# A change to a kernel

A Trainium2 kernel in Tile for eight cores. Each change is traced through the code before it is run; then its result is given, and at the end why.

## The inputs

From the reference program:

~~~python
D_MODEL = 1024
BATCH = 1
SEQ = 1024
DEPTH = 1
HEAD_DIM = 64
A_HEADS = 8
A_KV = 2
A_REP = A_HEADS // A_KV
A_WINDOW = 128
A_BLOCK = 128
B_HEADS = 8
B_KV = 2
B_REP = B_HEADS // B_KV
CMP_LEN = 32
CMP_STRIDE = 16
CMP_HIDDEN = 256
SEL_BLOCK = 64
SEL_TOPN = 16
SEL_Q_CHUNK = 64
B_WINDOW = 512
B_WIN_BLOCK = 128
N_BUCKETS = 32
MAX_EXACT = 16
MAX_DIST = 128
TOTAL_HEADS = A_HEADS + B_HEADS
N_GROUPS = 4
EXPERTS_PER_GROUP = 8
N_EXPERTS = N_GROUPS * EXPERTS_PER_GROUP
TOP_K_IN_GROUP = 2
EXPERT_FF = 512
MOE_BLOCK = 128
RMS_EPS = 1e-5
NEG = -1e30
FORCE = 1e9
A_QW = A_HEADS * HEAD_DIM
A_KVW = A_KV * HEAD_DIM
B_QW = B_HEADS * HEAD_DIM
B_KVW = B_KV * HEAD_DIM
IN_SIZES = (A_QW, A_KVW, A_KVW, B_QW, B_KVW, B_KVW, B_KVW, B_KVW, B_KVW, B_KVW, 3 * B_HEADS, 2 * D_MODEL)
IN_COLS = sum(IN_SIZES)
kernel_name = "hybrid_swa_sink_nsa_hier_moe"
_drawn_inputs = setup_float32
def setup_float32(seed: int = 0) -> dict:
    key = jax.random.key(0)
    keys = iter(jax.random.split(key, 24))
    nrm = lambda shape, scale: jax.random.normal(next(keys), shape, jnp.float32) * scale
    L = DEPTH
    return {
        "x": nrm((BATCH, SEQ, D_MODEL), 1.0),
        "rel_bias": nrm((N_BUCKETS, TOTAL_HEADS), 0.5),
        "norm_mix": 1.0 + nrm((L, D_MODEL), 0.1),
        "w_in": nrm((L, D_MODEL, IN_COLS), D_MODEL ** -0.5),
        "a_sinks": nrm((L, A_HEADS), 0.5),
        "cmp_pos_k": nrm((L, CMP_LEN, HEAD_DIM), 0.5),
        "cmp_w1_k": nrm((L, CMP_LEN * HEAD_DIM, CMP_HIDDEN), (CMP_LEN * HEAD_DIM) ** -0.5),
        "cmp_w2_k": nrm((L, CMP_HIDDEN, HEAD_DIM), CMP_HIDDEN ** -0.5),
        "cmp_pos_v": nrm((L, CMP_LEN, HEAD_DIM), 0.5),
        "cmp_w1_v": nrm((L, CMP_LEN * HEAD_DIM, CMP_HIDDEN), (CMP_LEN * HEAD_DIM) ** -0.5),
        "cmp_w2_v": nrm((L, CMP_HIDDEN, HEAD_DIM), CMP_HIDDEN ** -0.5),
        "w_br_a": nrm((L, A_QW, D_MODEL), A_QW ** -0.5),
        "w_br_b": nrm((L, B_QW, D_MODEL), B_QW ** -0.5),
        "w_out": nrm((L, D_MODEL, D_MODEL), D_MODEL ** -0.5),
        "norm_ffn": 1.0 + nrm((L, D_MODEL), 0.1),
        "w_group": nrm((L, D_MODEL, N_GROUPS), D_MODEL ** -0.5),
        "b_group": nrm((L, N_GROUPS), 0.01),
        "w_expert": nrm((L, D_MODEL, N_EXPERTS), D_MODEL ** -0.5),
        "b_expert": nrm((L, N_EXPERTS), 0.01),
        "w1": nrm((L, N_EXPERTS, D_MODEL, EXPERT_FF), D_MODEL ** -0.5),
        "w3": nrm((L, N_EXPERTS, D_MODEL, EXPERT_FF), D_MODEL ** -0.5),
        "w2": nrm((L, N_EXPERTS, EXPERT_FF, D_MODEL), EXPERT_FF ** -0.5),
        "norm_final": 1.0 + nrm((D_MODEL,), 0.1),
    }
def setup_float32(seed=0):
    import zlib
    import numpy as np
    out = dict(_drawn_inputs(seed))
    spreads = {}
    factors = {'a_sinks': 6.97, 'b_group': 3.968, 'b_expert': 4.384}
    for name, (base, spread) in spreads.items():
        noise = np.random.default_rng([zlib.crc32(name.encode()), seed]).standard_normal(out[name].shape)
        drawn = base * np.exp(spread * noise) if base else spread * noise
        out[name] = __import__('jax').numpy.asarray(drawn.astype(out[name].dtype))
    for name, factor in factors.items():
        out[name] = (out[name] * factor).astype(out[name].dtype)
    return out
def setup_inputs():
    return {k: jnp.asarray(v).astype(jnp.bfloat16) for k, v in setup_float32(0).items()}
~~~

## The kernel

This version passes the check below. Parts that the changes do not touch are left out, as marked.

~~~python
import math
import ml_dtypes
import numpy as np
import concourse.bass as bass
from concourse import mybir
from concourse.libnrt import PhysicalAddress, get_dma_mask_from_physical, logical_to_physical_core_id
BF = mybir.dt.bfloat16
F32 = mybir.dt.float32
I32 = mybir.dt.int32
U32 = mybir.dt.uint32
ALU = mybir.AluOpType
ACTF = mybir.ActivationFunctionType
AX = mybir.AxisListType
GROUPS = [list(range(8))]
NEG = -1e30
EPS = 1e-5
S = 1024
D = 1024
P = 128
DBG = False
def input_shard_spec():
    ax = ("core_a", "core_b", "hbm")
    return {
        "w1": (None, ax, None, None),
        "w3": (None, ax, None, None),
        "w2": (None, ax, None, None),
    }
def _bf(a):
    return np.ascontiguousarray(np.asarray(a, np.float32).astype(ml_dtypes.bfloat16))
def _bucket(n):
    n = np.maximum(n, 0)
    nf = np.maximum(n, 1).astype(np.float32)
    large = 16 + (np.log(nf / np.float32(16)) / np.float32(math.log(8.0)) * 16).astype(np.int32)
    large = np.minimum(large, 31)
    return np.where(n < 16, n, large)
def _constants():
# ... lines 37 to 59 left out
    c["iota"] = np.tile(np.arange(128, dtype=np.float32), (128, 1))
    c["iotab"] = _bf(np.tile(np.arange(128), (128, 1)))
# ... lines 62 to 68 left out
def kernel(tc, ins, outs):
    nc = tc.nc
    V, A, G, T, Y = nc.vector, nc.scalar, nc.gpsimd, nc.tensor, nc.sync
# ... lines 72 to 74 left out
    pid = nc.partition_id()
    consts = _constants()
    cd = {k: nc.inline_tensor(v, name="cst_" + k) for k, v in consts.items()}
    def dump(name, ap):
        if DBG:
            t = nc.dram_tensor("dbg_" + name, list(ap.shape), ap.dtype)
            Y.dma_start(out=t.ap() if hasattr(t, "ap") and callable(t.ap) else t[:], in_=ap)
    def bcast_row(src_row, n):
        return src_row.partition_broadcast(P)
    from contextlib import ExitStack
    with ExitStack() as top:
# ... lines 86 to 97 left out
        E = mybir.EngineType
# ... lines 99 to 103 left out
        zt = hold.tile([P, D], BF, name="zt")
        V.memset(zt[:], 0.0)
        xts = [xp.tile([P, D], BF, name="xt", bufs=8) for _ in range(8)]
        def load_x(i):
            Y.dma_start(out=xts[i][:], in_=x[0, i * P:(i + 1) * P, :])
        ident = hold.tile([P, P], BF, name="ident")
        relh = cp.tile([33, 2], BF, name="relh")
        V.memset(relh[:], 1.0)
        distoh = cp.tile([33, 768], BF, name="distoh")
        wKV = ap_.tile([P, 8, 128], BF, name="wKV")
        wQ = ap_.tile([P, 8, 128], BF, name="wQ")
        wG = ap_.tile([P, 8, 3], BF, name="wG")
        gnorm = cp.tile([8, P], BF, name="gnorm")
        gcolf = cp.tile([P, 8], F32, name="gcolf")
        g8col = cp.tile([P, 8], F32, name="g8col")
        mhalf = hold.tile([P, 8], F32, name="mhalf")
        V.memset(mhalf[:], -0.5)
        mhalf2 = cp.tile([P, 1], F32, name="mhalf2")
        onesm = hold.tile([P, P], BF, name="onesm")
        V.memset(onesm[:], 1.0)
        wrb = hold.tile([P, 8, 40], BF, name="wrb")
        V.memset(wrb[:], 0.0)
        rb_b = hold.tile([P, 40], BF, name="rb_b")
        V.memset(rb_b[:], NEG)
        def wcols(w, c0, col, n):
            Y.dma_start(out=w[:, :, c0:c0 + n], in_=w_in[0, :, bass.ds(col, n)].rearrange("(k p) c -> p k c", p=P))
        load_x(0)
        Y.dma_start(out=ident[:], in_=cd["ident"][:, :])
        load_x(1)
        Y.dma_start(out=gnorm[:], in_=ins["norm_mix"][0, :].rearrange("(k p) -> k p", p=P))
        A.activation(out=mhalf2[:], in_=mhalf[:, 0:1], func=ACTF.Square)
# ... lines 135 to 141 left out
        Y.dma_start(out=distoh[:], in_=cd["dist"][:, 768:1536])
        load_x(4)
        identf = hold.tile([P, P], F32, name="identf")
        Y.dma_start(out=identf[:], in_=cd["identf"][:, :])
        for i in range(5, 8):
            load_x(i)
        br = cp.tile([2, 2, 384], BF, name="br")
        scr = nc.dram_tensor("bias_rows", [2, 384], BF)
# ... lines 150 to 153 left out
        ccol_b = cp.tile([P, 1], BF, name="ccol_b")
        sink_b = cp.tile([P, 1], BF, name="sink_b")
        Y.dma_start(out=ccol_b[:], in_=ins["rel_bias"][31, bass.ds(pid + 8, 1)].partition_broadcast(P))
        Y.dma_start(out=sink_b[:], in_=ins["a_sinks"][0, bass.ds(pid, 1)].partition_broadcast(P))
        flip = cp.tile([P, P], BF, name="flip")
        m4 = cp.tile([P, P], BF, name="m4")
        posn = cp.tile([32, 128], BF, name="posn")
        cw2k = cp.tile([P, 2, 64], BF, name="cw2k")
        cw2v = cp.tile([P, 2, 64], BF, name="cw2v")
        mc = cp.tile([P, 512], BF, name="mc")
        Y.dma_start(out=flip[:], in_=cd["flip"][:, :])
        Y.dma_start(out=m4[:], in_=cd["m4"][:, :])
        Y.dma_start(out=posn[:, 0:64], in_=ins["cmp_pos_k"][0])
        Y.dma_start(out=posn[:, 64:128], in_=ins["cmp_pos_v"][0])
        Y.dma_start(out=cw2k[:], in_=ins["cmp_w2_k"][0].rearrange("(m p) d -> p m d", p=P))
        Y.dma_start(out=cw2v[:], in_=ins["cmp_w2_v"][0].rearrange("(m p) d -> p m d", p=P))
        Y.dma_start(out=mc[:], in_=cd["mc"][:, :])
        xres = hp.tile([P, D], BF, name="xres")
        gffn = hold.tile([P, D], BF, name="gffn")
        gfin = hold.tile([P, D], BF, name="gfin")
        iota = hold.tile([P, P], F32, name="iota")
        iotab = hold.tile([P, P], BF, name="iotab")
        tri = hold.tile([P, P], BF, name="tri")
        tok = hold.tile([P, 8, 4, 5], BF, name="tok")
        slotc = hold.tile([P, 2], F32, name="slotc")
# ... lines 179 to 192 left out
        wmg = ap_.tile([P, 8, 256], BF, name="wmg")
        dgs = ap_.tile([P, 8, P], F32, name="dgs", tag="big1")
        part = nc.dram_tensor("moe_part", [S + P, D], BF)
        hn_all = nc.dram_tensor("hn_all", [S, D], BF)
        w1s, w3s, w2s = {}, {}, {}
        nbank = [0]
        def bank(shape, dt):
            nbank[0] += 1
            if nbank[0] % 2:
                return psT.tile(shape, dt, name="st", tag="st")
            return psO.tile(shape, dt, name="ot", tag="ot")
        pw = psS.tile([P, 1024], F32, name="sp")
        def warm(n):
            for _ in range(n):
                T.matmul(pw[:, 0:512], lhsT=zt[:, 0:P], rhs=zt[:, 0:512], start=True, stop=True)
        xT = ap_.tile([P, 8, S], BF, name="xT", tag="big0")
        ss = ap_.tile([P, 8], F32, name="ss")
        rstd = ap_.tile([P, 8], F32, name="rstd")
        hrstd = ap_.tile([P, 8], F32, name="hrstd")
        rrow = ap_.tile([P, S], F32, name="rrow")
        rps = psS.tile([P, 1024], F32, name="sp")
        onesf = cp.tile([P, P], F32, name="onesf")
        V.memset(onesf[:], 1.0)
        junk2 = hold.tile([P, D], BF, name="junk2")
        junk3 = gffn
        def square(i):
            A.activation(out=junk2[:], in_=xts[i][:], func=ACTF.Square, scale=1.0 / 32.0, accum_out=ss[:, i:i + 1])
        def square_v(i):
            V.scalar_tensor_tensor(out=junk3[:], in0=xts[i][:], scalar=1.0 / 1024.0, in1=xts[i][:], op0=ALU.mult, op1=ALU.mult, accum_out=ss[:, i:i + 1])
        def root(i, n):
            V.tensor_scalar(out=rstd[:, i:i + n], in0=ss[:, i:i + n], scalar1=EPS, scalar2=None, op0=ALU.add)
            G.tensor_tensor(out=rstd[:, i:i + n], in0=rstd[:, i:i + n], in1=mhalf[:, 0:n], op=ALU.pow)
        def spread(i, eng):
            dg = dgs[:, i, :]
            eng.tensor_scalar(out=dg, in0=identf[:], scalar1=rstd[:, i:i + 1], scalar2=None, op0=ALU.mult)
            T.matmul(rps[:, i * P:(i + 1) * P], lhsT=onesf[:], rhs=dg, start=True, stop=True)
        tps = {}
        def turn(i):
            tps[i] = bank([P, 8, P], BF)
            for k in range(8):
                T.transpose(out=tps[i][:, k, :], in_=xts[i][:, k * P:(k + 1) * P], identity=ident[:])
        def keep(i, eng):
            (A.copy if eng is A else V.tensor_copy)(out=xT[:, :, i * P:(i + 1) * P], in_=tps[i][:])
        qA = ap_.tile([P, S], BF, name="qA")
        qB = ap_.tile([P, S], BF, name="qB")
        kA = ap_.tile([P, S], BF, name="kA")
        kS = ap_.tile([P, S], BF, name="kS")
        kW = ap_.tile([P, S], BF, name="kW")
        kcm = ap_.tile([64, 64], BF, name="kcm")
        vcm = ap_.tile([P, P], BF, name="vcm")
        V.memset(vcm[:], 0.0)
        vA = ap_.tile([P, 8, 64], BF, name="vA")
        vS = ap_.tile([P, 8, 64], BF, name="vS")
        vW = ap_.tile([P, 8, 64], BF, name="vW")
        gate = ap_.tile([P, 8, 3], F32, name="gate")
        kck = ap_.tile([P, S + 32], BF, name="kck")
        kcv = ap_.tile([P, S + 32], BF, name="kcv")
        pay = ap_.tile([P, 1024], BF, name="pay")
        recv = wp.tile([P, 8, 1024], BF, name="recv", tag="late")
        ccol = cp.tile([P, 1], F32, name="ccol")
        sinkc = cp.tile([P, 1], F32, name="sinkc")
        nsink = cp.tile([P, 1], F32, name="nsink")
        btile = cp.tile([P, 2, 256], BF, name="btile")
        hid = ap_.tile([P, 4, 64], BF, name="hid")
        V.memset(hid[:, :, 63:64], 0.0)
        def gain(w, c0, c1):
            G.tensor_tensor(out=w[:, :, c0:c1], in0=w[:, :, c0:c1], in1=(g8col if w is wQ else gcolf)[:].unsqueeze(2).to_broadcast([P, 8, c1 - c0]), op=ALU.mult)
        def project(h, w, pp=None, ks=range(8)):
            pp = bank([P, 512], F32) if pp is None else pp
            for k in ks:
                T.matmul(pp[:], lhsT=w[:, k, :], rhs=xT[:, k, h * 512:(h + 1) * 512], start=(k == 0), stop=(k == 7))
            return pp
        def keep_rows(dst, pp, lo, n, h):
            V.tensor_tensor(out=dst, in0=pp[lo:lo + n, :], in1=rrow[lo:lo + n, h * 512:(h + 1) * 512], op=ALU.mult)
        def project_t(h, w, m):
            pv = bank([P, 512], F32)
            for i in range(4):
                for k in range(8):
                    T.matmul(pv[:, i * m:i * m + m], lhsT=xT[:, k, (4 * h + i) * P:(4 * h + i + 1) * P], rhs=w[:, k, :], start=(k == 0), stop=(k == 7))
            return pv[:, 0:4 * m].rearrange("p (i c) -> p i c", c=m)
        def keep_t(dst, pv, h, m):
            V.tensor_tensor(out=dst, in0=pv, in1=rstd[:, 4 * h:4 * h + 4].unsqueeze(2).to_broadcast([P, 4, m]), op=ALU.mult)
# ... lines 275 to 283 left out
        T.transpose(out=gp[:], in_=gnorm[:], identity=ident[0:8, 0:8])
        V.tensor_copy(out=gcolf[:], in_=gp[:])
        keep(1, V)
        V.tensor_scalar(out=g8col[:], in0=gcolf[:], scalar1=0.125, scalar2=None, op0=ALU.mult)
# ... lines 288 to 324 left out
        A.copy(out=rrow[:, 0:512], in_=rps[:, 0:512])
        A.copy(out=rrow[:, 512:1024], in_=rps[:, 512:1024])
# ... lines 327 to 329 left out
        Y.dma_start(out=wmg[:], in_=w_in[0, :, bass.ds(pid * 256 + 2072, 256)].rearrange("(k p) c -> p k c", p=P))
# ... lines 331 to 337 left out
        with tc.collective(replica_groups=GROUPS, shared_outs=[recv[:]], sems=1, stream="kv") as cc:
            inc = cc.remote_dma_broadcast_einops(recv[:], pay[:], remote_sem=cc.sems[0], repeat="R p f -> S p R f")
            cc.wait_inc(cc.sems[0], inc, acquire=[recv[:]])
        def release(dst, src):
            G.tensor_copy(out=dst, in_=src)
        cw1 = ap_.tile([P, 2, 16, 256], BF, name="cw1", tag="big1")
        release(cw1[0:1, 0, 0, 0:1], pay[0:1, 0:1])
        release(cw1[0:1, 1, 0, 0:1], pay[0:1, 0:1])
        Y.dma_start(out=cw1[:, 0], in_=ins["cmp_w1_k"][0].rearrange("(l p) h -> p l h", p=P))
        Y.dma_start(out=cw1[:, 1], in_=ins["cmp_w1_v"][0].rearrange("(l p) h -> p l h", p=P))
# ... lines 348 to 355 left out
        V.tensor_scalar(out=hrstd[:], in0=rstd[:], scalar1=0.5, scalar2=None, op0=ALU.mult)
        V.tensor_copy(out=ccol[:], in_=ccol_b[:])
        V.tensor_copy(out=sinkc[:], in_=sink_b[:])
        V.tensor_scalar(out=nsink[:], in0=sinkc[:], scalar1=-1.0, scalar2=None, op0=ALU.mult)
        V.tensor_scalar(out=qB[64:65, :], in0=kS[64:65, :], scalar1=ccol[64:65, :], scalar2=None, op0=ALU.mult)
        A.activation(out=gate[:], in_=gate[:], func=ACTF.Tanh, scale=0.5)
        V.tensor_scalar(out=gate[:], in0=gate[:], scalar1=1.0, scalar2=0.5, op0=ALU.add, op1=ALU.mult)
        pt = bank([P, 512], BF)
        T.transpose(out=pt[:, 0:32], in_=posn[:], identity=ident[0:32, 0:32])
# ... lines 365 to 367 left out
        mgs = hp.tile([P, 8, 256], BF, name="mgs")
        tg = hp.tile([P, 2048], BF, name="tg")
        def merge_gate(c):
            pg = bank([P, 512], F32)
            for ii in range(2):
                for k in range(8):
                    T.matmul(pg[:, ii * 256:(ii + 1) * 256], lhsT=xT[:, k, (2 * c + ii) * P:(2 * c + ii + 1) * P], rhs=wmg[:, k, :], start=(k == 0), stop=(k == 7))
            for ii in range(2):
                A.activation(out=mgs[:, 2 * c + ii, :], in_=pg[:, ii * 256:(ii + 1) * 256], func=ACTF.Tanh, scale=hrstd[:, 2 * c + ii:2 * c + ii + 1])
# ... lines 377 to 380 left out
        for e in range(3):
            w1s[e] = wp.tile([P, 8, 512], BF, name=f"w1_{e}")
            w3s[e] = wp.tile([P, 8, 512], BF, name=f"w3_{e}")
        def load_w(e, which, src):
            t = (w1s, w2s, w3s)[which - 1][e]
            release(t[0:1, 0, 0:1], src)
            Y.dma_start(out=t[:, :, :], in_=ins[f"w{which}"][0, e].rearrange("(k p) f -> p k f", p=P))
# ... lines 388 to 390 left out
        def slot(kd):
            return bass.ds(grp * 4 + kd, 1)
        def turn_values(kd, v):
            pt = psT.tile([P, 8, 64], BF, name="st", tag="st")
            for i in range(8):
                T.transpose(out=pt[:, i, :], in_=recv[0:64, slot(kd), i * P:(i + 1) * P], identity=ident[0:64, 0:64])
            V.tensor_copy(out=v[:], in_=pt[:])
        csl = slot(1)
        V.tensor_copy(out=kA[0:64, :], in_=recv[64:128, slot(0), :])
        A.copy(out=kck[0:64, 0:1024], in_=recv[64:128, csl, :])
        V.tensor_copy(out=kck[64:128, 0:1023], in_=recv[64:128, csl, 1:1024])
        V.tensor_copy(out=kcv[0:64, 0:1024], in_=recv[0:64, csl, :])
        V.tensor_copy(out=kcv[64:128, 0:1023], in_=recv[0:64, csl, 1:1024])
        G.tensor_copy(out=kS[0:64, :], in_=recv[64:128, slot(2), :])
        G.tensor_copy(out=kW[0:64, :], in_=recv[64:128, slot(3), :])
        w2p = wp.tile([P, 2, 4, D], BF, name="w2p", tag="late")
        w2s[0], w2s[1] = w2p[:, 0], w2p[:, 1]
        osend = hp.tile([P, 8, P], BF, name="osend")
        orecv = hp.tile([P, 2, 8, 64], BF, name="orecv")
        den = ap_.tile([P, 8, 3], F32, name="den")
        neg = ap_.tile([P, 8, 3], F32, name="neg")
        denA = ap_.tile([P, 8], F32, name="denA")
        negA = ap_.tile([P, 8], F32, name="negA")
        es_a = ap_.tile([P, 8], F32, name="es_a")
        def near(sp, c, n, i, q, k, hh):
            b0 = i + 1 - n // P
            T.matmul(sp[:, c:c + n], lhsT=flip[:], rhs=btile[:, hh, 256 - n:256], start=True, stop=False)
            T.matmul(sp[:, c:c + n], lhsT=q[0:64, i * P:(i + 1) * P], rhs=k[0:64, b0 * P:b0 * P + n], start=False, stop=True)
        oA = psO.tile([P, 8, 64], F32, name="ot", tag="ot")
        def a_scores(g):
            sp = psS.tile([P, 1024], F32, name="sp")
# ... lines 422 to 431 left out
            pr = pTp.tile([P, 1024], BF, name="prc", bufs=2)
# ... lines 433 to 437 left out
        def a_values(g, pr):
            pt = psT.tile([P, 8, P], BF, name="st", tag="st")
            lo = 0 if g else 1
            for b in range(lo, 8):
                T.transpose(out=pt[:, b, :], in_=pr[:, b * P:(b + 1) * P], identity=ident[:])
            pT = pTp.tile([P, 8, P], BF, name="pT", bufs=3)
            V.tensor_copy(out=pT[:, lo:8], in_=pt[:, lo:8])
            for ii in range(4):
                i = 4 * g + ii
                if i:
                    T.matmul(oA[:, i, :], lhsT=pT[:, 2 * ii, :], rhs=vA[:, i - 1, :], start=True, stop=False)
                T.matmul(oA[:, i, :], lhsT=pT[:, 2 * ii + 1, :], rhs=vA[:, i, :], start=(i == 0), stop=True)
        def a_end():
            A.activation(out=es_a[:], in_=negA[:], func=ACTF.Exp, bias=sinkc[:])
            V.tensor_tensor(out=denA[:], in0=denA[:], in1=es_a[:], op=ALU.add)
            V.reciprocal(out=denA[:], in_=denA[:])
            V.tensor_tensor(out=osend[:, :, 0:64], in0=oA[:], in1=denA[:].unsqueeze(2).to_broadcast([P, 8, 64]), op=ALU.mult)
        xh = ap_.tile([P, 4, 63], F32, name="xh")
        x2 = ap_.tile([P, 4, 63], F32, name="x2")
        bcol = ap_.tile([P, 4], F32, name="bcol")
        phs = {}
        def compress(kv):
            t = kcv if kv else kck
            ph = phs[kv] = psT.tile([P, 2, 65], F32, name="st", tag="st")
            for m in range(2):
                for l in range(16):
                    T.matmul(ph[:, m, :], lhsT=cw1[:, kv, l, m * 128:(m + 1) * 128], rhs=t[:, 2 * l:2 * l + 1025:16],
                             start=(l == 0), stop=(l == 15), skip_group_check=True)
            c = slice(2 * kv, 2 * kv + 2)
            V.tensor_copy(out=bcol[:, c], in_=ph[:, :, 64])
            V.tensor_tensor(out=xh[:, c, :], in0=ph[:, :, 0:63], in1=bcol[:, c].unsqueeze(2).to_broadcast([P, 2, 63]), op=ALU.add)
        def gelu2():
            V.tensor_tensor(out=x2[:], in0=xh[:], in1=xh[:], op=ALU.mult)
            V.tensor_scalar(out=x2[:], in0=x2[:], scalar1=0.044715, scalar2=1.0, op0=ALU.mult, op1=ALU.add)
            V.tensor_tensor(out=x2[:], in0=x2[:], in1=xh[:], op=ALU.mult)
            A.activation(out=x2[:], in_=x2[:], func=ACTF.Tanh, scale=math.sqrt(2.0 / math.pi))
        def gelu2_end():
            V.scalar_tensor_tensor(out=hid[:, :, 0:63], in0=x2[:], scalar=1.0, in1=xh[:], op0=ALU.add, op1=ALU.mult)
            pk = psT.tile([P, 512], F32, name="st", tag="st")
            for m in range(2):
                T.matmul(pk[0:64, 0:64], lhsT=cw2k[:, m, :], rhs=hid[:, m, :], start=(m == 0), stop=(m == 1))
            for m in range(2):
                T.matmul(pk[0:64, 64:128], lhsT=hid[:, 2 + m, :], rhs=cw2v[:, m, :], start=(m == 0), stop=(m == 1))
            V.tensor_scalar(out=kcm[:], in0=pk[0:64, 0:64], scalar1=0.5, scalar2=None, op0=ALU.mult)
            for half in range(2):
                A.activation(out=vcm[half * 64:half * 64 + 64, half * 64:half * 64 + 64], in_=pk[0:64, 64:128], func=ACTF.Copy, scale=0.5)
        pcT = ap_.tile([P, 4, P], BF, name="pcT")
        sc = ap_.tile([P, 8, 64], F32, name="sc")
        pcs = ap_.tile([P, 8, 64], BF, name="pcs")
        def compressed_scores():
            sp = psS.tile([P, 1024], F32, name="sp")
            T.matmul(sp[:, 0:512], lhsT=ident[:], rhs=mc[:], start=True, stop=False, skip_group_check=True)
            for i in range(8):
                T.matmul(sp[:, i * 64:(i + 1) * 64], lhsT=qB[0:64, i * P:(i + 1) * P], rhs=kcm[:], start=False, stop=(i == 7), skip_group_check=True)
            s3 = sp[:, 0:512].rearrange("p (i n) -> p i n", n=64)
            V.tensor_reduce(out=neg[:, :, 0], in_=s3, axis=AX.X, op=ALU.max, negate=True)
            V.tensor_scalar(out=neg[:, :, 0], in0=neg[:, :, 0], scalar1=1e20, scalar2=None, op0=ALU.min)
            V.tensor_tensor(out=sc[:], in0=s3, in1=neg[:, :, 0:1].to_broadcast([P, 8, 64]), op=ALU.add)
            A.activation(out=pcs[:], in_=sc[:], func=ACTF.Exp)
        def compressed_turn():
            V.tensor_reduce(out=den[:, :, 0], in_=pcs[:], axis=AX.X, op=ALU.add)
            V.tensor_scalar(out=den[:, :, 0], in0=den[:, :, 0], scalar1=1e-30, scalar2=None, op0=ALU.max)
            pt = psT.tile([P, 4, P], BF, name="st", tag="st")
            for c in range(4):
                T.transpose(out=pt[:, c, :], in_=pcs[:, 2 * c:2 * c + 2, :].rearrange("p i n -> p (i n)"), identity=ident[:])
            A.copy(out=pcT[:], in_=pt[:])
        def score_mm(i, k, wb, edge):
            jlo = max(0, i - wb)
            sp = psS.tile([P, 1024], F32, name="sp")
# ... lines 507 to 522 left out
        def score_exp(i, spc, bi):
            sp, col, blocks = spc
            ng = neg[:, i, bi:bi + 1]
            V.tensor_reduce(out=ng, in_=sp[:, 0:col], axis=AX.X, op=ALU.max, negate=True)
            pr = pTp.tile([P, 1024 if bi == 1 else 640], BF, name="prc" if bi == 1 else "pr", bufs=2)
            A.activation(out=pr[:, 0:col], in_=sp[:, 0:col], func=ACTF.Exp, bias=ng, accum_out=den[:, i, bi:bi + 1])
            return pr, blocks
        def turn_probs(pr, blocks):
            pt = psT.tile([P, 8, P], BF, name="st", tag="st")
            for b in range(len(blocks)):
                T.transpose(out=pt[:, b, :], in_=pr[:, b * P:(b + 1) * P], identity=ident[:])
            return pt
        def keep_probs(pt, blocks, eng):
            pT = pTp.tile([P, 8, P], BF, name="pT", bufs=3)
            (A.copy if eng is A else V.tensor_copy)(out=pT[:, 0:len(blocks)], in_=pt[:, 0:len(blocks)])
            return pT
        def values(o, pT, blocks, v):
            for n, j in enumerate(blocks):
                T.matmul(o, lhsT=pT[:, n, :], rhs=v[:, j, :], start=(n == 0), stop=(n == len(blocks) - 1))
        obs = {}
        def b_end(pi):
            i = 2 * pi
            T.matmul(obs[pi][:, :, 0, :], lhsT=pcT[:, pi, :], rhs=vcm[:].rearrange("p (a d) -> p a d", a=2), start=True, stop=True)
            r = ap_.tile([P, 2, 3], F32, name="rg", bufs=2)
            V.reciprocal(out=r[:], in_=den[:, i:i + 2, :])
            V.tensor_tensor(out=r[:], in0=r[:], in1=gate[:, i:i + 2, :], op=ALU.mult)
            ac = ap_.tile([P, 2, 3, 64], F32, name="ac", bufs=2)
            V.tensor_tensor(out=ac[:], in0=obs[pi][:], in1=r[:].unsqueeze(3).to_broadcast([P, 2, 3, 64]), op=ALU.mult)
            eng = V if pi == 3 else G
            eng.tensor_tensor(out=ac[:, :, 0, :], in0=ac[:, :, 0, :], in1=ac[:, :, 1, :], op=ALU.add)
            eng.tensor_tensor(out=osend[:, i:i + 2, 64:128], in0=ac[:, :, 0, :], in1=ac[:, :, 2, :], op=ALU.add)
        p0 = a_scores(0)
        turn_values(0, vA)
        compress(0)
        p1 = a_scores(1)
        turn_values(2, vS)
        turn_values(3, vW)
        a_values(0, p0)
        compress(1)
        gelu2()
        a_values(1, p1)
        wbr = ap_.tile([P, 8, D], BF, name="wbr", tag="big0")
        wout = ap_.tile([P, 8, D], BF, name="wout", tag="big1")
# ... lines 566 to 568 left out
        def load_m(t, k0, nm, r0, src):
            release(t[0:1, k0, 0:1], src)
            Y.dma_start(out=t[:, k0:k0 + 4, :], in_=ins[nm][0, r0:r0 + 512].rearrange("(k p) c -> p k c", p=P))
        ps_ = pw_ = None
        for i in range(9):
            if i < 8:
                s_sp = score_mm(i, kS, 7, False)
                if i == 0:
                    gelu2_end()
            if i:
                tS = turn_probs(*ps_)
            if i < 8:
# ... lines 581 to 583 left out
                if i < 2:
                    load_w(0, 1 + 2 * i, den[0:1, i, 1:2])
                else:
                    steps[i](den[0:1, i, 1:2])
            if i:
                kS_ = keep_probs(tS, ps_[1], V)
            if i < 8:
                w_sp = score_mm(i, kW, 4, True)
            if i:
                tW = turn_probs(*pw_)
                kW_ = keep_probs(tW, pw_[1], A if i in (4, 5, 6, 7) else V)
            if i < 8:
                w_pr = score_exp(i, w_sp, 2)
# ... lines 597 to 600 left out
            if i:
                pi = (i - 1) // 2
                if i % 2:
                    obs[pi] = psO.tile([P, 2, 3, 64], F32, name="ot", tag="ot")
# ... lines 605 to 610 left out
            if i == 1:
                with tc.collective(replica_groups=GROUPS, shared_outs=[tg[:]], sems=1, stream="mg") as cc:
                    inc = cc.remote_dma_broadcast_einops(tg[:].rearrange("p (r f) -> p r f", r=8), mgs[:], remote_sem=cc.sems[0], rearrange="R p S f -> S p R f")
                    cc.wait_inc(cc.sems[0], inc, acquire=[tg[:]])
            ps_, pw_ = s_pr, w_pr
        dump("osend", osend[:].rearrange("p a b -> p (a b)"))
        with tc.collective(replica_groups=GROUPS, shared_outs=[orecv[:]], sems=1) as cc:
            inc = cc.remote_dma_broadcast_einops(orecv[:], osend[:].rearrange("p s (a f) -> p s a f", a=2), remote_sem=cc.sems[0], rearrange="R p S a f -> S p a R f")
            cc.wait_inc(cc.sems[0], inc, acquire=[orecv[:]])
        ordered.close()
        for which, e in ((1, 2), (3, 2)):
            load_w(e, which, orecv[0:1, 0, 0, 0:1])
        load_w(0, 2, orecv[0:1, 0, 0, 0:1])
        oT = hp.tile([P, 2, 4, P], BF, name="oT")
        for ab in range(2):
            pt = bank([P, 4, P], BF)
            for c in range(4):
                T.transpose(out=pt[:, c, :], in_=orecv[:, ab, 2 * c:2 * c + 2, :].rearrange("p r f -> p (r f)"), identity=ident[:])
            (A.copy if ab else V.tensor_copy)(out=oT[:, ab], in_=pt[:])
        merT = hp.tile([P, 8, P], BF, name="merT")
        ya = psS.tile([P, 1024], F32, name="sp")
        yb = psS.tile([P, 1024], F32, name="sp")
        for c in range(2):
            cs = slice(c * 512, (c + 1) * 512)
            for k in range(4):
                T.matmul(ya[:, cs], lhsT=oT[:, 0, k, :], rhs=wbr[:, k, cs], start=(k == 0), stop=(k == 3))
            for k in range(4):
                T.matmul(yb[:, cs], lhsT=oT[:, 1, k, :], rhs=wbr[:, 4 + k, cs], start=(k == 0), stop=(k == 3))
            ma = hp.tile([P, 512], F32, name="ma")
            mb = hp.tile([P, 512], F32, name="mb")
            mer = hp.tile([P, 512], BF, name="mer", bufs=2)
            V.scalar_tensor_tensor(out=ma[:], in0=tg[:, cs], scalar=1.0, in1=ya[:, cs], op0=ALU.add, op1=ALU.mult)
            V.scalar_tensor_tensor(out=mb[:], in0=tg[:, 1024 + c * 512:1536 + c * 512], scalar=1.0, in1=yb[:, cs], op0=ALU.add, op1=ALU.mult)
            V.tensor_tensor(out=mer[:], in0=ma[:], in1=mb[:], op=ALU.add)
            pt = bank([P, 4, P], BF)
            for k in range(4):
                T.transpose(out=pt[:, k, :], in_=mer[:, k * P:(k + 1) * P], identity=ident[:])
            A.copy(out=merT[:, c * 4:c * 4 + 4, :], in_=pt[:])
        hres = hold.tile([P, D], F32, name="hres")
        hg = hold.tile([P, D], F32, name="hg")
        st2 = hold.tile([P, 8], F32, name="st2")
        for c in range(2):
            cs = slice(c * 512, (c + 1) * 512)
            mo = bank([P, 512], F32)
            for k in range(8):
                T.matmul(mo[:], lhsT=merT[:, k, :], rhs=wout[:, k, cs], start=(k == 0), stop=(k == 7))
            V.scalar_tensor_tensor(out=hres[:, cs], in0=mo[:], scalar=0.5, in1=xres[:, cs], op0=ALU.mult, op1=ALU.add)
            A.activation(out=junk2[:, cs], in_=hres[:, cs], func=ACTF.Square, scale=1.0 / 32.0, accum_out=st2[:, c:c + 1])
            V.tensor_tensor(out=hg[:, cs], in0=hres[:, cs], in1=gffn[:, cs], op=ALU.mult)
        dump("hres", hres[:])
        G.tensor_tensor(out=st2[:, 2:3], in0=st2[:, 0:1], in1=st2[:, 1:2], op=ALU.add)
        G.tensor_scalar(out=st2[:, 2:3], in0=st2[:, 2:3], scalar1=EPS, scalar2=None, op0=ALU.add)
        G.tensor_tensor(out=st2[:, 2:3], in0=st2[:, 2:3], in1=mhalf[:, 0:1], op=ALU.pow)
        es1.close()
        mp = top.enter_context(tc.sbuf_pool(name="moe", bufs=1, reuse_waits="tile"))
        ps = top.enter_context(tc.psum_pool(name="ps_m", bufs=1))
        hnb = mp.tile([P, D], BF, name="hnb")
        fin = mp.tile([P, 8, D], BF, name="fin")
        V.tensor_scalar(out=hnb[:, 0:512], in0=hg[:, 0:512], scalar1=st2[:, 2:3], scalar2=None, op0=ALU.mult)
        A.activation(out=hnb[:, 512:1024], in_=hg[:, 512:1024], func=ACTF.Copy, scale=st2[:, 2:3])
        with tc.collective(replica_groups=GROUPS, shared_outs=[hn_all[:, :]], sems=1, stream="hn") as cc:
            inc = cc.remote_dma_broadcast_einops(hn_all[:, :], hnb[:], remote_sem=cc.sems[0], repeat="R p f -> S (R p) f")
            cc.wait_inc(cc.sems[0], inc, acquire=[hn_all[:, :]])
        for e in range(2, 4):
            w2s[e] = mp.tile([P, 4, D], BF, name=f"w2_{e}")
        w1s[3] = mp.tile([P, 8, 512], BF, name="w1_3")
        w3s[3] = mp.tile([P, 8, 512], BF, name="w3_3")
        wr = mp.tile([P, 8, 40], F32, name="wr")
        G.tensor_copy(out=wr[:], in_=wrb[:])
        rbias = mp.tile([P, 40], F32, name="rbias")
        G.tensor_copy(out=rbias[:], in_=rb_b[:])
        hnT = mp.tile([P, 8, P], F32, name="hnT")
        for hh in range(2):
            pt = ps.tile([P, 4, P], F32, name="pb", bufs=2)
            for c in range(4):
                T.transpose(out=pt[:, c, :], in_=hg[:, (hh * 4 + c) * P:(hh * 4 + c + 1) * P], identity=identf[:])
            (V.tensor_copy if hh else A.copy)(out=hnT[:, hh * 4:hh * 4 + 4, :], in_=pt[:])
        pl = ps.tile([P, 512], F32, name="pb", bufs=2)
        for k in range(8):
            T.matmul(pl[:, 0:40], lhsT=hnT[:, k, :], rhs=wr[:, k, :], start=(k == 0), stop=(k == 7))
        lg = mp.tile([P, 40], F32, name="lg")
        V.scalar_tensor_tensor(out=lg[:], in0=pl[:, 0:40], scalar=st2[:, 2:3], in1=rbias[:], op0=ALU.mult, op1=ALU.add)
        g8 = mp.tile([P, 8], F32, name="g8")
        gi8 = mp.tile([P, 8], U32, name="gi8")
        gif = mp.tile([P, 1], F32, name="gif")
        rs = mp.tile([P, 8], F32, name="rs")
        ge = mp.tile([P, 4], F32, name="ge")
        V.max(out=g8[:], in_=lg[:, 0:8])
        V.max_index(out=gi8[:], in_max=g8[:], in_values=lg[:, 0:8])
        V.tensor_copy(out=gif[:], in_=gi8[:, 0:1])
        V.tensor_scalar(out=rs[:, 0:1], in0=g8[:, 0:1], scalar1=-1.0, scalar2=None, op0=ALU.mult)
        A.activation(out=ge[:], in_=lg[:, 0:4], func=ACTF.Exp, bias=rs[:, 0:1], accum_out=rs[:, 1:2])
        gm = mp.tile([P, 4], F32, name="gm")
        V.tensor_scalar(out=gm[:], in0=iota[:, 0:4], scalar1=gif[:], scalar2=NEG, op0=ALU.not_equal, op1=ALU.mult)
        em = mp.tile([P, 32], F32, name="em")
        V.tensor_tensor(out=em[:].rearrange("p (g e) -> p g e", e=8), in0=lg[:, 8:40].rearrange("p (g e) -> p g e", e=8),
                        in1=gm[:].unsqueeze(2).to_broadcast([P, 4, 8]), op=ALU.add)
        e8 = mp.tile([P, 8], F32, name="e8")
        ei8 = mp.tile([P, 8], U32, name="ei8")
        eif = mp.tile([P, 2], F32, name="eif")
        V.max(out=e8[:], in_=em[:])
        V.max_index(out=ei8[:], in_max=e8[:], in_values=em[:])
        V.tensor_copy(out=eif[:], in_=ei8[:, 0:2])
        V.tensor_tensor(out=rs[:, 2:3], in0=e8[:, 1:2], in1=e8[:, 0:1], op=ALU.subtract)
        A.activation(out=rs[:, 3:4], in_=rs[:, 2:3], func=ACTF.Exp)
        V.scalar_tensor_tensor(out=rs[:, 4:5], in0=rs[:, 3:4], scalar=1.0, in1=rs[:, 1:2], op0=ALU.add, op1=ALU.mult)
        V.reciprocal(out=rs[:, 5:6], in_=rs[:, 4:5])
        V.tensor_tensor(out=rs[:, 6:7], in0=rs[:, 5:6], in1=rs[:, 3:4], op=ALU.mult)
        wmine = mp.tile([P, 2, 32], F32, name="wmine")
        wall = mp.tile([P, 8, 2, 32], F32, name="wall")
        w2nd = mp.tile([P, 2, 32], F32, name="w2nd")
        V.tensor_scalar(out=wmine[:, 1, :], in0=iota[:, 0:32], scalar1=eif[:, 0:1], scalar2=None, op0=ALU.is_equal)
        V.tensor_scalar(out=w2nd[:, 1, :], in0=iota[:, 0:32], scalar1=eif[:, 1:2], scalar2=None, op0=ALU.is_equal)
        V.tensor_scalar(out=w2nd[:, 0, :], in0=w2nd[:, 1, :], scalar1=rs[:, 6:7], scalar2=None, op0=ALU.mult)
        V.scalar_tensor_tensor(out=wmine[:, 0, :], in0=wmine[:, 1, :], scalar=rs[:, 5:6], in1=w2nd[:, 0, :], op0=ALU.mult, op1=ALU.add)
        V.tensor_tensor(out=wmine[:, 1, :], in0=wmine[:, 1, :], in1=w2nd[:, 1, :], op=ALU.add)
        dump("wmine", wmine[:].rearrange("p a b -> p (a b)"))
        with tc.collective(replica_groups=GROUPS, shared_outs=[wall[:]], sems=1, stream="wr") as cc:
            inc = cc.remote_dma_broadcast_einops(wall[:], wmine[:], remote_sem=cc.sems[0], repeat="R p a f -> S p R a f")
            cc.wait_inc(cc.sems[0], inc, acquire=[wall[:]])
        load_w(1, 2, wall[0:1, 0, 0, 0:1])
        load_w(2, 2, wall[0:1, 0, 0, 0:1])
        mkb = mp.tile([P, 8, 4], BF, name="mkb")
        mkn = mp.tile([P, 8, 4], F32, name="mkn")
        wl = mp.tile([P, 8, 4], F32, name="wl")
        own = bass.ds(pid * 4, 4)
        V.tensor_copy(out=mkb[:], in_=wall[:, :, 1, own])
        pc = ps.tile([P, 512], F32, name="pb", bufs=2)
        T.matmul(pc[:, 0:32], lhsT=tri[:], rhs=mkb[:].rearrange("p t e -> p (t e)"), start=True, stop=False, skip_group_check=True)
        for t in range(7):
            T.matmul(pc[:, 4 * t + 4:32].rearrange("p (t e) -> p t e", e=4), lhsT=onesm[:],
                     rhs=mkb[:, t:t + 1, :].to_broadcast([P, 7 - t, 4]), start=False, stop=(t == 6), skip_group_check=True)
        V.tensor_scalar(out=mkn[:], in0=wall[:, :, 1, own], scalar1=1.0, scalar2=1e6, op0=ALU.subtract, op1=ALU.mult)
        V.tensor_copy(out=wl[:], in_=wall[:, :, 0, own])
        pos = mp.tile([P, 32], F32, name="pos")
        V.tensor_tensor(out=pos[:], in0=pc[:, 0:32], in1=mkn[:].rearrange("p t e -> p (t e)"), op=ALU.add)
        V.tensor_copy(out=tok[:, :, :, 3], in_=wl[:])
        V.tensor_tensor(out=tok[:, :, :, 4], in0=wl[:], in1=tok[:, :, :, 3], op=ALU.subtract)
        pn = ps.tile([P, 512], F32, name="pb", bufs=2)
        for t in range(8):
            T.matmul(pn[:, 0:4], lhsT=onesm[:], rhs=mkb[:, t, :], start=(t == 0), stop=(t == 7))
        cmax = mp.tile([P, 1], F32, name="cmax")
        V.tensor_reduce(out=cmax[:], in_=pn[:, 0:4], axis=AX.X, op=ALU.max)
        nri = mp.tile([P, 1], I32, name="nri")
        V.tensor_copy(out=nri[:], in_=cmax[:])
        def moe_round(first=False):
            gis, sis, wss, xgs = [], [], [], []
            for e in range(4):
                oh = mp.tile([P, 8, P], BF, name="oh", bufs=2)
                pi = ps.tile([P, 512], F32, name="pb", bufs=2)
                for t in range(8):
                    V.tensor_scalar(out=oh[:, t, :], in0=iotab[:], scalar1=pos[:, 4 * t + e:4 * t + e + 1], scalar2=None, op0=ALU.is_equal)
                    T.matmul(pi[:, 0:5], lhsT=oh[:, t, :], rhs=tok[:, t, e, :], start=(t == 0), stop=(t == 7))
                ix = mp.tile([P, 5], F32, name="ix", bufs=4)
                V.tensor_copy(out=ix[:], in_=pi[:, 0:5])
                gi = mp.tile([P, 1], I32, name="gi", bufs=4)
                V.tensor_tensor(out=gi[:], in0=ix[:, 0:1], in1=ix[:, 1:2], op=ALU.add)
                xg = mp.tile([P, D], BF, name="xg", bufs=4)
                G.indirect_dma_start(out=xg[:], out_offset=None, in_=hn_all[:, :], in_offset=bass.IndirectOffsetOnAxis(ap=gi[:], axis=0))
                sf = mp.tile([P, 1], F32, name="sf", bufs=4)
                si = mp.tile([P, 1], I32, name="si", bufs=4)
                ws = mp.tile([P, 1], F32, name="ws", bufs=4)
                V.scalar_tensor_tensor(out=sf[:], in0=ix[:, 2:3], scalar=slotc[:, 1:2], in1=gi[:], op0=ALU.mult, op1=ALU.add)
                V.tensor_scalar(out=si[:], in0=sf[:], scalar1=slotc[:, 0:1], scalar2=None, op0=ALU.add)
                V.tensor_tensor(out=ws[:], in0=ix[:, 3:4], in1=ix[:, 4:5], op=ALU.add)
                sis.append(si)
                wss.append(ws)
                xgs.append(xg)
            if first:
                load_w(3, 1, xgs[3][0:1, 0:1])
                load_w(3, 3, xgs[3][0:1, 0:1])
                load_w(3, 2, xgs[3][0:1, 0:1])
            for e in range(4):
                xgT = mp.tile([P, 8, P], BF, name="xgT", bufs=2)
                pt = ps.tile([P, 8, P], BF, name="pb", bufs=2)
                for k in range(8):
                    T.transpose(out=pt[:, k, :], in_=xgs[e][:, k * P:(k + 1) * P], identity=ident[:])
                V.tensor_copy(out=xgT[:, 0:4], in_=pt[:, 0:4])
                A.copy(out=xgT[:, 4:8], in_=pt[:, 4:8])
                p1 = ps.tile([P, 512], F32, name="p1", bufs=1)
                p3 = ps.tile([P, 512], F32, name="p3", bufs=1)
                for w, pp in ((w1s[e], p1), (w3s[e], p3)):
                    for f in range(4):
                        for k in range(8):
                            T.matmul(pp[:, f * P:(f + 1) * P], lhsT=w[:, k, f * P:(f + 1) * P], rhs=xgT[:, k, :],
                                     start=(k == 0), stop=(k == 7))
                th = mp.tile([P, 512], F32, name="th", bufs=2)
                A.activation(out=th[:], in_=p1[:], func=ACTF.Tanh, scale=0.5)
                V.scalar_tensor_tensor(out=th[:], in0=th[:], scalar=1.0, in1=p1[:], op0=ALU.add, op1=ALU.mult)
                hT = mp.tile([P, 512], BF, name="hT", bufs=2)
                V.scalar_tensor_tensor(out=hT[:], in0=th[:], scalar=0.5, in1=p3[:], op0=ALU.mult, op1=ALU.mult)
                y = mp.tile([P, D], BF, name="y", bufs=2)
                if first:
                    V.memset(fin[:, 2 * e:2 * e + 2, :], 0.0)
                py = ps.tile([P, 1024], F32, name="py", bufs=2)
                for c in range(2):
                    for f in range(4):
                        T.matmul(py[:, c * 512:(c + 1) * 512], lhsT=hT[:, f * P:(f + 1) * P], rhs=w2s[e][:, f, c * 512:(c + 1) * 512],
                                 start=(f == 0), stop=(f == 3))
                A.activation(out=y[:, 0:512], in_=py[:, 0:512], func=ACTF.Copy, scale=wss[e][:])
                V.tensor_scalar(out=y[:, 512:1024], in0=py[:, 512:1024], scalar1=wss[e][:], scalar2=None, op0=ALU.mult)
                G.indirect_dma_start(out=part[:, :], out_offset=bass.IndirectOffsetOnAxis(ap=sis[e][:], axis=0), in_=y[:], in_offset=None,
                                     compute_op=ALU.add)
        moe_round(True)
        cnt = nc.values_load(nri[0:1, 0:1], min_val=0, max_val=1024)
        with tc.If(cnt > 128):
            with tc.For_i(128, cnt, 128):
                V.tensor_scalar(out=pos[:], in0=pos[:], scalar1=128.0, scalar2=None, op0=ALU.subtract)
                moe_round()
        every = mp.tile([P, 2, 8, 512], BF, name="every")
        with tc.collective(replica_groups=GROUPS, shared_outs=[every[:]], sems=2, stream="rs") as cc:
            for c in range(2):
                inc = cc.remote_dma_broadcast_einops(every[:, c], part[0:S, c * 512:(c + 1) * 512], remote_sem=cc.sems[c], rearrange="R (S p) d -> S p R d", sizes={"p": P})
                cc.wait_inc(cc.sems[c], inc, acquire=[every[:, c]])
        hf = mp.tile([P, D], F32, name="hf")
        pe = ps.tile([P, 1024], F32, name="py", bufs=2)
        for c in range(2):
            cs = slice(c * 512, (c + 1) * 512)
            for r in range(8):
                T.matmul(pe[:, cs], lhsT=ident[:], rhs=every[:, c, r, :], start=(r == 0), stop=(r == 7))
            V.tensor_tensor(out=hf[:, cs], in0=hres[:, cs], in1=pe[:, cs], op=ALU.add)
            A.activation(out=junk2[:, cs], in_=hf[:, cs], func=ACTF.Square, scale=1.0 / 32.0, accum_out=st2[:, 3 + c:4 + c])
        dump("hf", hf[:])
        G.tensor_tensor(out=st2[:, 5:6], in0=st2[:, 3:4], in1=st2[:, 4:5], op=ALU.add)
        G.tensor_scalar(out=st2[:, 5:6], in0=st2[:, 5:6], scalar1=EPS, scalar2=None, op0=ALU.add)
        G.tensor_tensor(out=st2[:, 5:6], in0=st2[:, 5:6], in1=mhalf[:, 0:1], op=ALU.pow)
        ob = mp.tile([P, D], BF, name="ob", tag="hnb")
        V.scalar_tensor_tensor(out=ob[:], in0=hf[:], scalar=st2[:, 5:6], in1=gfin[:], op0=ALU.mult, op1=ALU.mult)
        with tc.collective(replica_groups=GROUPS, shared_outs=[fin[:]], sems=1, stream="fin") as cc:
            for arm in tc.SwitchCoreId([E.Pool], n=128):
                first = arm.logical - arm.logical % 8
                phys = [logical_to_physical_core_id(first + r, arm.node_id_4) for r in range(8)]
                me = arm.logical % 8
                if me:
                    pa = PhysicalAddress.from_phys(phys[0], node_id=arm.node_id_4)
                    cc.remote_dma(fin[:, me, :], ob[:], remote_sem=cc.sems[0], pid=pa.pnc, routing_id=pa.rid,
                                  dma_engine_mask=get_dma_mask_from_physical(phys[me], phys[0]))
                else:
                    got = sum(bin(get_dma_mask_from_physical(phys[r], phys[0])).count("1") for r in range(1, 8))
                    cc.wait_entry_barrier(synchronizes=[fin[:]])
                    cc.wait_inc(cc.sems[0], got, acquire=[fin[:]])
        ov = out[0].rearrange("(t p) d -> p t d", p=P)
        Y.dma_start(out=ov[:, 0, :], in_=ob[:])
        for t in (1, 3, 5, 7):
            n = min(2, 8 - t)
            (Y if t % 4 == 1 else A).dma_start(out=ov[:, t:t + n, :], in_=fin[:, t:t + n, :])
~~~

## The check

Each version is built for the chip and then run in the instruction-level simulator with its race detector on. The run must end, and the outputs must be finite and agree with the reference within bounds. A version can fail by a data race, a semaphore race, a deadlock, NaN or inf, wrong values, a read of memory that it has not written, or a refusal by the build. The simulator fills memory that was never written with NaN and refuses most reads of bytes that still belong to an earlier tile. Tile gives a tile its slot at its first write; tiles of one tag take their slots in the order in which the code first writes them, while other ready work may be reordered; a deadlock over slots is found when the kernel is built. The race detector takes semaphore waits and drains, with what follows from them, as order. Queue order serves between TensorE's matmuls and transposes, except in the row-tile case below; on another engine it does not order a compute instruction's write after an earlier compute instruction's read, whatever the distance. It also counts as data races, when nothing orders them, two engines on one PSUM bank and 32-partition quadrant, reads included; two matmuls from different row tiles of one tiling mode into one bank and quadrant; and two Pool instructions in which different Q7 cores both read or both write the same 16 partitions, the cores being counted from each operand's start partition. A wait on an engine's compute instruction covers its earlier compute instructions. Most reads of SBUF or PSUM bytes last written under another tensor's name are refused, padding included.

## Change 1, to the kernel above

~~~diff
--- before.py
+++ after.py
@@ -665,7 +665,7 @@
         mp = top.enter_context(tc.sbuf_pool(name="moe", bufs=1, reuse_waits="tile"))
         ps = top.enter_context(tc.psum_pool(name="ps_m", bufs=1))
         hnb = mp.tile([P, D], BF, name="hnb")
-        fin = mp.tile([P, 8, D], BF, name="fin")
+        fin = mp.tile([P, 2, 8, 512], BF, name="fin")
         V.tensor_scalar(out=hnb[:, 0:512], in0=hg[:, 0:512], scalar1=st2[:, 2:3], scalar2=None, op0=ALU.mult)
         A.activation(out=hnb[:, 512:1024], in_=hg[:, 512:1024], func=ACTF.Copy, scale=st2[:, 2:3])
         with tc.collective(replica_groups=GROUPS, shared_outs=[hn_all[:, :]], sems=1, stream="hn") as cc:
@@ -754,7 +754,7 @@
         nri = mp.tile([P, 1], I32, name="nri")
         V.tensor_copy(out=nri[:], in_=cmax[:])
         def moe_round(first=False):
-            gis, sis, wss, xgs = [], [], [], []
+            ys, sis, wss, xgs = [], [], [], []
             for e in range(4):
                 oh = mp.tile([P, 8, P], BF, name="oh", bufs=2)
                 pi = ps.tile([P, 512], F32, name="pb", bufs=2)
@@ -801,7 +801,7 @@
                 V.scalar_tensor_tensor(out=hT[:], in0=th[:], scalar=0.5, in1=p3[:], op0=ALU.mult, op1=ALU.mult)
                 y = mp.tile([P, D], BF, name="y", bufs=2)
                 if first:
-                    V.memset(fin[:, 2 * e:2 * e + 2, :], 0.0)
+                    V.memset(fin[:, e // 2, 4 * (e % 2):4 * (e % 2) + 4, :], 0.0)
                 py = ps.tile([P, 1024], F32, name="py", bufs=2)
                 for c in range(2):
                     for f in range(4):
@@ -811,7 +811,15 @@
                 V.tensor_scalar(out=y[:, 512:1024], in0=py[:, 512:1024], scalar1=wss[e][:], scalar2=None, op0=ALU.mult)
                 G.indirect_dma_start(out=part[:, :], out_offset=bass.IndirectOffsetOnAxis(ap=sis[e][:], axis=0), in_=y[:], in_offset=None,
                                      compute_op=ALU.add)
-        moe_round(True)
+                ys.append(y)
+            return ys
+        ys = moe_round(True)
+        pe = ps.tile([P, 1024], F32, name="py", bufs=2)
+        for c in range(2):
+            T.matmul(pe[:, c * 512:(c + 1) * 512], lhsT=identf[:], rhs=hres[:, c * 512:(c + 1) * 512], start=True, stop=False)
+        warm = ps.tile([P, 512], F32, name="p1", bufs=1)
+        for _ in range(36):
+            T.matmul(warm[:], lhsT=ys[3][:, 0:P], rhs=ys[3][:, 0:512], start=True, stop=True)
         cnt = nc.values_load(nri[0:1, 0:1], min_val=0, max_val=1024)
         with tc.If(cnt > 128):
             with tc.For_i(128, cnt, 128):
@@ -822,35 +830,38 @@
             for c in range(2):
                 inc = cc.remote_dma_broadcast_einops(every[:, c], part[0:S, c * 512:(c + 1) * 512], remote_sem=cc.sems[c], rearrange="R (S p) d -> S p R d", sizes={"p": P})
                 cc.wait_inc(cc.sems[c], inc, acquire=[every[:, c]])
-        hf = mp.tile([P, D], F32, name="hf")
-        pe = ps.tile([P, 1024], F32, name="py", bufs=2)
+        hg2 = mp.tile([P, D], F32, name="hg2")
         for c in range(2):
             cs = slice(c * 512, (c + 1) * 512)
             for r in range(8):
-                T.matmul(pe[:, cs], lhsT=ident[:], rhs=every[:, c, r, :], start=(r == 0), stop=(r == 7))
-            V.tensor_tensor(out=hf[:, cs], in0=hres[:, cs], in1=pe[:, cs], op=ALU.add)
-            A.activation(out=junk2[:, cs], in_=hf[:, cs], func=ACTF.Square, scale=1.0 / 32.0, accum_out=st2[:, 3 + c:4 + c])
-        dump("hf", hf[:])
-        G.tensor_tensor(out=st2[:, 5:6], in0=st2[:, 3:4], in1=st2[:, 4:5], op=ALU.add)
-        G.tensor_scalar(out=st2[:, 5:6], in0=st2[:, 5:6], scalar1=EPS, scalar2=None, op0=ALU.add)
+                T.matmul(pe[:, cs], lhsT=ident[:], rhs=every[:, c, r, :], start=False, stop=(r == 7))
+            A.activation(out=junk2[:, cs], in_=pe[:, cs], func=ACTF.Square, scale=1.0 / 32.0, accum_out=st2[:, 3 + c:4 + c])
+            V.tensor_tensor(out=hg2[:, cs], in0=pe[:, cs], in1=gfin[:, cs], op=ALU.mult)
+        V.scalar_tensor_tensor(out=st2[:, 5:6], in0=st2[:, 3:4], scalar=EPS, in1=st2[:, 4:5], op0=ALU.add, op1=ALU.add)
         G.tensor_tensor(out=st2[:, 5:6], in0=st2[:, 5:6], in1=mhalf[:, 0:1], op=ALU.pow)
-        ob = mp.tile([P, D], BF, name="ob", tag="hnb")
-        V.scalar_tensor_tensor(out=ob[:], in0=hf[:], scalar=st2[:, 5:6], in1=gfin[:], op0=ALU.mult, op1=ALU.mult)
-        with tc.collective(replica_groups=GROUPS, shared_outs=[fin[:]], sems=1, stream="fin") as cc:
+        obs2 = [mp.tile([P, 512], BF, name=f"ob{c}") for c in range(2)]
+        V.tensor_scalar(out=obs2[0][:], in0=hg2[:, 0:512], scalar1=st2[:, 5:6], scalar2=None, op0=ALU.mult)
+        A.activation(out=obs2[1][:], in_=hg2[:, 512:1024], func=ACTF.Copy, scale=st2[:, 5:6])
+        with tc.collective(replica_groups=GROUPS, shared_outs=[fin[:]], sems=2, stream="fin") as cc:
             for arm in tc.SwitchCoreId([E.Pool], n=128):
                 first = arm.logical - arm.logical % 8
                 phys = [logical_to_physical_core_id(first + r, arm.node_id_4) for r in range(8)]
                 me = arm.logical % 8
                 if me:
                     pa = PhysicalAddress.from_phys(phys[0], node_id=arm.node_id_4)
-                    cc.remote_dma(fin[:, me, :], ob[:], remote_sem=cc.sems[0], pid=pa.pnc, routing_id=pa.rid,
-                                  dma_engine_mask=get_dma_mask_from_physical(phys[me], phys[0]))
+                    for c in range(2):
+                        cc.remote_dma(fin[:, c, me, :], obs2[c][:], remote_sem=cc.sems[c], pid=pa.pnc, routing_id=pa.rid,
+                                      dma_engine_mask=get_dma_mask_from_physical(phys[me], phys[0]))
                 else:
                     got = sum(bin(get_dma_mask_from_physical(phys[r], phys[0])).count("1") for r in range(1, 8))
                     cc.wait_entry_barrier(synchronizes=[fin[:]])
-                    cc.wait_inc(cc.sems[0], got, acquire=[fin[:]])
+                    for c in range(2):
+                        cc.wait_inc(cc.sems[c], got, acquire=[fin[:, c]])
         ov = out[0].rearrange("(t p) d -> p t d", p=P)
-        Y.dma_start(out=ov[:, 0, :], in_=ob[:])
-        for t in (1, 3, 5, 7):
-            n = min(2, 8 - t)
-            (Y if t % 4 == 1 else A).dma_start(out=ov[:, t:t + n, :], in_=fin[:, t:t + n, :])
+        for c in range(2):
+            cs = slice(c * 512, (c + 1) * 512)
+            (A if c else Y).dma_start(out=ov[:, 0, cs], in_=obs2[c][:])
+        for c in range(2):
+            cs = slice(c * 512, (c + 1) * 512)
+            Y.dma_start(out=ov[:, 1:4, cs], in_=fin[:, c, 1:4, :])
+            A.dma_start(out=ov[:, 4:8, cs], in_=fin[:, c, 4:8, :])
~~~

### Trace

1. The hunks, in order.
 - `fin` becomes `[P, 2, 8, 512]` (still 16 KiB per partition).
 - `gis` is dropped, and `ys` collects the y tiles and is returned.
 - The `fin` memset is re-indexed.
 - `pe` (PSUM tag `py`) is now taken before the `If`, and opened with `identf` x `hres`, `stop=False`.
 - `warm` (tag `p1`) takes 36 matmuls on `ys[3]`.
 - `hf` goes and `hg2` comes. The identity sums use `start=False`, and A and V both read `pe`.
 - The two Pool ops on `st2` become one V op.
 - `ob` becomes `ob0` and `ob1` without tag `hnb`.
 - The `fin` collective has two semaphores.
 - The output DMAs are split in column halves.

2. Memset of `fin`, `fin[:, e // 2, 4 * (e % 2):4 * (e % 2) + 4, :]`: e=0 gives [0, 0:4], e=1 [0, 4:8], e=2 [1, 0:4], e=3 [1, 4:8]. All 8192 elements per partition are covered once. Cores other than 0 therefore still store zeros rather than unwritten bytes.

3. Names. `gis` has no remaining use in the printed body; `gi` is used directly. `warm` rebinds the earlier `def warm(n)`. Calls made while the earlier lines ran saw the function, and no printed line after the rebinding calls it. `ys` has four entries, so `ys[3]` exists.

4. PSUM space in `ps_m`. `pb` 2 x 1 bank, `p1` 1, `p3` 1, `py` 2 x 2 banks: 8 banks. `pe` and `warm` reuse existing tags, so the total stays 8.

5. Can `pe`, held over the conditional loop, starve `py`? In round one py0 to py3 go through two slots. `pe` is written fifth, into a slot freed when `A.activation(out=y[:, 0:512]...` and `V.tensor_scalar(out=y[:, 512:1024]...` of an earlier tile have read it. Its release waits for the readers after `every`, so one slot is left for the loop. Trip one: py(0) takes the free slot, is written by 8 matmuls and read by A and V, then released; py(1) takes it again, and so on to py(3). Nothing that frees py(e) depends on py(e+1) or on `pe`. Slots come from a free pool and not by strict alternation, so one free slot serialises the tiles without a cycle. If the `If` is not taken, the question does not arise.

6. Tag `p1`. `warm` is first written after the p1 tile of e=3. That tile is read by the Tanh and the following V op, both ahead of `ys[3]`, which `warm` needs anyway. Its release follows its own 36th matmul, and nothing reads it. The loop's p1 comes after. No cycle.

7. Tag `y`, two slots: ys[2] and ys[3] are last. `warm` reads `ys[3][:, 0:P]` and `[:, 0:512]`, written by `A.activation(out=y[:, 0:512]...`, bf16 in SBUF, legal as both operands. The loop's second y waits for the later of the scatter and the warm matmuls; both are already issued. Unused slots gather a valid row with a zero weight, so y is finite.

8. Does the accumulation in `pe` survive? The opening pair has `start=True` on bank 0 (c=0) and on bank 1 (c=1). The Trainium skill's PSUM page says that a first matmul clears the written bits over its whole 2 KiB bank and quadrants, and that later ones add where the bit is set. The c=1 opening touches only its own bank. `warm`, `pb`, `p1`, `p3` and the loop's `py` are in other banks while `pe` is live. So r=0 with `start=False` finds all 512 columns set on 128 partitions and adds; r=7 closes. The sum is hres + the eight parts, the former `hf`. Each group covers identical columns from start to stop, so no partial overlap arises.

9. Operands of the opening: `identf` fp32 [128,128] and `hres` fp32 [128,512], both in `hold`, matching in dtype. `identf` was loaded by DMA and `hres` written in both halves before `es1.close()`. The later bf16 matmuls add into fp32 words in PSUM; the operand width does not alter the accumulator.

10. A bank conflict in the new tail? `A.activation(out=junk2[:, cs], in_=pe[:, cs]...` and `V.tensor_tensor(out=hg2[:, cs], in0=pe[:, cs]...` both read one bank with no data dependency between them, and reads against reads count. The two are accesses to one tensor, and same-bank pairs of two engines within a tensor are serialised by Tile's bank tracker. TensorE writing bank 1 while A reads bank 0 touches different banks. V has a single PSUM input, `gfin` being in SBUF. This suspicion is answered by the tracker.

11. Statistics. c=0 writes `st2[:, 3:4]` and c=1 `st2[:, 4:5]`. The V op computes (st3 + EPS) + st4 into column 5, then Pool raises it to -0.5. With scale 1/32 squared = 1/1024 the two halves add to the mean square. V, Pool, A and V handoffs are tracked dependencies. The two removed Pool instructions carried no handwritten wait. The Pool neighbour that remains reads columns written by V and `mhalf`, an old constant.

12. Outputs. `obs2[0]` = hg2[:, 0:512] x st2[5] on V, `obs2[1]` = the rest on A with a pointer scale; hg2 is sum x gfin, so the product is the same up to rounding. Pointer scalars are fp32. `junk2`, bf16, is only a discard. Both `ob` tiles are written whole before being read, under their own names. Space: hf's 4 KiB becomes hg2's 4 KiB, plus 2 KiB for the ob tiles that no longer share `hnb`. The pool total is not formed here.

13. Collective `fin`. On core me=3, c=0 sends [128,512] to `fin[:, 0, 3, :]` with sems[0], c=1 to `fin[:, 1, 3, :]` with sems[1]. Ranks 1 to 7 hit disjoint rows. Core 0 counts `got`, the mask bits of seven senders, and each semaphore receives exactly one DMA per sender, so each reaches `got` once. No semaphore is shared by two DMAs of one sender, which would have let a partial count pass. Each wait acquires `fin[:, c]`; together they cover the tile. The collective's `shared_outs` still names all of `fin`, so the memsets precede remote arrival.

14. Final stores. Row tile 0 comes from `obs2[c]` in both halves, 1:4 on Y and 4:8 on A from `fin[:, c, ...]`. Shapes [128,3,512] and [128,4,512] match on both sides. Tiles 0..7 by two halves are written once each, with no overlap. On core 0 the reads follow the acquires; `fin[:, c, 0, :]` is never read.

15. Weighing. No value, count or range disagrees. The riskiest new access is `pe` kept open over the `If` and loop: the free-pool slot rule and its private banks, with `start=False` only after the `start=True` opening, close it. Next is the A and V pair on one `pe` bank, closed by same-bank serialisation. Residual doubt lies in 2 KiB of unsummed space and slot handling in the loop. The forecast is a pass.

Verdict before the run: it passes the check (chance of passing: 80 in 100).

### Result

The version deadlocked.

~~~text
concourse.bass_interp.DeadlockException: Deadlock detected!
Tile py_2250 (needed by I-2024, BassTileConditionalBlock from kernel.py::824) is waiting for a slot of tag 'py' (without tag= or offset=, a tile's tag is its name) of pool 'ps_m' (bufs=2); only 1 of that tag's slots is held (by py_1970), but this control-flow block can't start until as many are free as its body uses.
If the tiles on a line above must be live at the same time, raise bufs= for their tag or give some of them another tag.
Core 0, ins I-2562, InstRemoteDMABroadcastHostgenTriggerAnt from kernel.py::831 deadlocked waiting for instruction I-2557, InstDMACopy from kernel.py::812 to complete in instruction I-2562
Core 0, ins I-2562, InstRemoteDMABroadcastHostgenTriggerAnt from kernel.py::831 deadlocked waiting for instruction I-2263, InstDMACopy from kernel.py::812 to complete in instruction I-2562
Core 0, ins I-2563, InstRemoteWaitInc from kernel.py::832 deadlocked waiting for instruction I-2562, InstRemoteDMABroadcastHostgenTriggerAnt from kernel.py::831 to complete in instruction I-2563
Core 0, ins I-2564, InstRemoteDMABroadcastHostgenTriggerAnt from kernel.py::831 deadlocked waiting for instruction I-2459, InstDMACo
~~~

## Trying a fix

The message says that the `If` of line 824 cannot start: its body uses both slots of `py`, and `py_1970` holds one. By the code `py_1970` is `pe`, written by the `identf` matmuls before the `If` and last read after `every` has arrived. `every` waits for the scatters of line 812, some of them in the loop body, so the block waits for `pe`, `pe` for lines 831 and 832, and these for the block. Step 5 took one free slot as enough; a control-flow block asks for all its slots at its start. The change's `pe` lines before the `If` set it off. With `py` kept at two slots and the body as it is, a repair must leave both slots free there. The banks sum to 8, so a separate tag has no room; opening `pe` after the `If` needs none. `warm` and `ys[3]` end before it. The message's last line is cut.

~~~diff
--- before.py
+++ after.py
@@ -815,7 +815,4 @@
             return ys
         ys = moe_round(True)
-        pe = ps.tile([P, 1024], F32, name="py", bufs=2)
-        for c in range(2):
-            T.matmul(pe[:, c * 512:(c + 1) * 512], lhsT=identf[:], rhs=hres[:, c * 512:(c + 1) * 512], start=True, stop=False)
         warm = ps.tile([P, 512], F32, name="p1", bufs=1)
         for _ in range(36):
@@ -826,4 +823,7 @@
                 V.tensor_scalar(out=pos[:], in0=pos[:], scalar1=128.0, scalar2=None, op0=ALU.subtract)
                 moe_round()
+        pe = ps.tile([P, 1024], F32, name="py", bufs=2)
+        for c in range(2):
+            T.matmul(pe[:, c * 512:(c + 1) * 512], lhsT=identf[:], rhs=hres[:, c * 512:(c + 1) * 512], start=True, stop=False)
         every = mp.tile([P, 2, 8, 512], BF, name="every")
         with tc.collective(replica_groups=GROUPS, shared_outs=[every[:]], sems=2, stream="rs") as cc:
~~~

At the `If` every earlier `py` tile has its readers ahead of the block, so both slots come free. `pe` is then opened in a free slot, still before the collective that fills `every`, and its sum is unchanged. No space is added. What remains is what the deadlock may have hidden: the A and V reads of one `pe` bank, which Tile orders, and the two counts of the `fin` collective, each reached by one send per rank. A pass is likely. Chance of passing: 88 in 100.

The patched version passed the check.

The run bears out that `pe`, first written ahead of the `If`, caused the deadlock; it does not test the `warm` matmuls or the split `fin` collective alone, and the patched version was not run on a chip. The patch cures the fault. It gives up opening `pe` before the conditional block. The forecast's "one send per rank" holds for ranks 1 to 7: rank 0 sends nothing in the `fin` collective.

## Why change 1 failed

The rule that decides is in the message: a control-flow block "can't start until as many are free as its body uses". The block is ordered as one unit, and by the message's rule its body's tiles cannot here start taking slots one at a time while `pe`, outside, holds one of the two slots and still waits for the block. In the kernel before the change, `pe` was first written after the loop, so no tile that needed the block's scatters held a `py` slot when the block began.

On a chip. The build stops while the instructions are being ordered, so no program exists and nothing reaches a chip.

The trace in hindsight. Step 5 went wrong. It asked the right question and closed it with "Slots come from a free pool and not by strict alternation, so one free slot serialises the tiles without a cycle." That describes tiles allocated one by one; it was assumed to hold inside a conditional. The printed code gave the numbers: `bufs=2`, and four `py` tiles in `moe_round()`.

Its last sentence, "If the `If` is not taken, the question does not arise", is false too: ordering happens at build time, whatever `cnt` is. Step 15 relied on the same rule for `pe`. Step 7 also let the loop's `y` tiles wait one by one. By the message's rule the block itself waits for the `y` slots, which is harmless here because the first round's scatters and the `warm` matmuls do not depend on the block. Step 6 reached a right result: `warm` is released by its own last matmul, which does not depend on the block, and the patched version keeps it there.

To carry over, for a body that itself first writes all the tiles of the tag that it uses, as here: when a tile of that tag is first written before an `If` or loop and last read after it, count the slots of its tag that the body uses: the block needs that many free before it starts, so it is a deadlock when tiles whose readers depend on the block hold so many slots that fewer are left. Where the body uses all of them, one slot held by such a tile outside is enough.
